# A change to a kernel

A Trainium2 kernel in raw Bass. Each change is traced through the code before it is run; then its result is given, and at the end why.

## The inputs

From the reference program:

~~~python
D_MODEL = 1024
BATCH = 1
SEQ = 256
DEPTH = 2
HEAD_DIM = 64
LRU_WIDTH = D_MODEL // 2
LRU_BLOCKS = LRU_WIDTH // HEAD_DIM
SB_HEADS = D_MODEL // 256
FOX_HEADS = D_MODEL // 256
SB_WIDTH = SB_HEADS * HEAD_DIM
FOX_WIDTH = FOX_HEADS * HEAD_DIM
D_MIX = LRU_WIDTH + SB_WIDTH + FOX_WIDTH
CONV_WIDTH = 4
LRU_C = 8.0
D_FF = 2816
Q_BLOCK = 128
N_SUB = 3
EPS = 1e-6
SPLIT_SIZES = (LRU_WIDTH, LRU_WIDTH,
               SB_WIDTH, SB_WIDTH, SB_WIDTH,
               FOX_WIDTH, FOX_WIDTH, FOX_WIDTH,
               FOX_HEADS)
N_IN = sum(SPLIT_SIZES)
SPLIT_POINTS = tuple(int(v) for v in np.cumsum(SPLIT_SIZES)[:-1])
CHUNK = 64
NEG_INF = -1e30
N_MIXERS = 4
GROUP_W = D_MODEL // N_MIXERS
D_MIX_2 = N_MIXERS * GROUP_W
POOL_WINDOWS = (2, 4, 8, 16)
N_POOL_GROUPS = len(POOL_WINDOWS)
POOL_GROUP = GROUP_W // N_POOL_GROUPS
CA_HEADS = GROUP_W // HEAD_DIM
CA_LEFT_CHUNKS = 8
CA_MAX_REL = 256
CA_REL_SIZE = CHUNK + CA_MAX_REL
SA_HEADS = GROUP_W // HEAD_DIM
def setup_inputs(seed=0):
    out = dict(first_inputs(seed))
    for name, value in second_inputs(seed + 1).items():
        if name != "x":
            out[name + "_2"] = value
    return out
def setup_inputs(seed=0):
    import zlib
    import numpy as np
    out = dict(_drawn_inputs(seed))
    spreads = {}
    factors = {'b_rgate': 8.0,
     'b_igate': 8.0,
     'g_mix_2': 3.311,
     'pool_scale_2': 4.66,
     'ca_rel_2': 2.877,
     'mla_g_cq_2': 8.0,
     'mla_g_ckv_2': 7.61,
     'g_group_2': 4.321,
     'g_ffn_2': 4.576}
    for name, (base, spread) in spreads.items():
        noise = np.random.default_rng([zlib.crc32(name.encode()), seed]).standard_normal(out[name].shape)
        drawn = base * np.exp(spread * noise) if base else spread * noise
        out[name] = jnp.asarray(drawn.astype(out[name].dtype))
    for name, factor in factors.items():
        out[name] = (out[name] * factor).astype(out[name].dtype)
    return out
~~~

## The kernel

This version passes the check below. Parts that the changes do not touch are left out, as marked.

~~~python
from contextlib import ExitStack
import numpy as np
import concourse.bass as bass
from concourse import mybir
F32 = mybir.dt.float32
F32R = mybir.dt.float32r
ALU = mybir.AluOpType
ACT = mybir.ActivationFunctionType
AX = mybir.AxisListType
D = 1024
S = 256
# ... lines 12 to 18 stand in the diff
NSLOT = 4
NSPLIT = 4
# ... lines 21 to 23 left out
def columns(spec):
    at, out = 0, {}
    for name, n in spec:
        out[name] = at
        at += n
    return out, at
CONST_SPEC = [("ident", 128), ("ones", 128), ("eps", 1), ("one", 1), ("bd", 128), ("ntri", 128), ("partner", 96), ("rev", 128), ("cos", 256), ("sin", 256),
              ("cnt", 512), ("causal", 128), ("nones", 128), ("chunk", 256), ("sbpos", 128), ("sb01", 128),
              ("onehot", 320)]
CONST, NCONST = columns(CONST_SPEC)
FIRST = CONST["bd"]
VEC_SPEC = [("gfinal", 8), ("t5", 4), ("lam", 8)]
for _l in range(2):
    VEC_SPEC += [(f"bada{_l}", 72), (f"gnorm{_l}", 24), (f"convw{_l}", 16), (f"convb{_l}", 4), (f"br{_l}", 4),
                 (f"bi{_l}", 4), (f"gmix{_l}", 8), (f"gqk{_l}", 2), (f"bf{_l}", 1),
                 (f"bmod{_l}", 48), (f"g2mix{_l}", 8), (f"gcq{_l}", 2), (f"gckv{_l}", 1),
                 (f"ggroup{_l}", 8), (f"gffn{_l}", 8), (f"wf{_l}", 32)]
VEC, NVEC = columns(VEC_SPEC)
SUBS = [("ffn", 0, 0), ("mix1", 0, 1), ("ffn", 0, 2), ("ffn", 1, 0), ("mix1", 1, 1), ("ffn", 1, 2),
        ("mix2", 0, 0), ("ffn", 0, 1), ("mix2", 1, 0), ("ffn", 1, 1)]
# ... lines 44 to 50 stand in the diff
TR0 = {1: 0, 4: 3, 6: 6, 8: 15}
MIX_AT = {1: 0, 4: 1, 6: 2, 8: 3}
PROJ0 = {1: 0, 4: 10, 6: 20, 8: 30}
ROUNDS = {"mix1": ((0, 1, 2, 3), (6, 7, 4, 5)), "mix2": ((6, 7, 0, 1, 4, 5), (2, 3))}
OTILES = {"mix1": ((6, 0), (6, 1), (4, 0), (4, 1)), "mix2": ((6, 0), (0, 0), (6, 1), (0, 1), (4, 0), (4, 1), (2, 0), (2, 1))}
OUT0 = {1: 0, 4: 4, 6: 8, 8: 16}
ADA_AT = {"mix1": (3, 5, 8), "mix2": (1, 2, 3)}
def ada_halves(n, t):
# ... lines 59 to 65 stand in the diff
def build(nc, A):
    ctx = ExitStack()
    with ctx:
        def sb(name, shape, dtype=F32):
            return ctx.enter_context(nc.sbuf_tensor(name, shape, dtype))
        def sem(name):
            return ctx.enter_context(nc.semaphore(name))
        PS = ctx.enter_context(nc.psum_tensor("PS", [128, 8, 512], F32))
        ring = sb("ring", [128, NSLOT, SLOT])
        X = sb("X", [128, KD, S])
        HH = sb("HH", [128, KD, S + 2], F32R)
        HL = sb("HL", [128, KD, S + 2], F32R)
        WH = sb("WH", [128, NSPLIT, HALF], F32R)
        WL = sb("WL", [128, NSPLIT, HALF], F32R)
# ... lines 80 to 86 stand in the diff
        SM_ = sb("SMALL", [128, 188])
        R = sb("R", [128, S])
        CB = sb("CB", [128, 2, D])
# ... lines 90 to 97 stand in the diff
        s_t5, s_toe_sa, s_toe_ca, s_out = sem("s_t5"), sem("s_toe_sa"), sem("s_toe_ca"), sem("s_out")
        s_hi, s_lo, s_half = sem("s_hi"), sem("s_lo"), sem("s_half")
        s_cload, s_cb, s_mod, s_shift = sem("s_cload"), sem("s_cb"), sem("s_mod"), sem("s_shift")
        s_astep, s_dstep = sem("s_astep"), sem("s_dstep")
        s_xr, s_xg, s_xgl, s_fss, s_frs, s_fa, s_fd = (sem("s_" + k) for k in ("xr", "xg", "xgl", "fss", "frs", "fa", "fd"))
        s_xt, s_x0, s_sq, s_ss, s_r = sem("s_xt"), sem("s_x0"), sem("s_sq"), sem("s_ss"), sem("s_r")
        s_xn, s_hh, s_hl = sem("s_xn"), sem("s_hh"), sem("s_hl")
        s_ab, s_yh, s_yl, s_psum, s_free, s_early = (sem("s_" + k) for k in ("ab", "yh", "yl", "psum", "free", "early"))
# ... lines 106 to 112 stand in the diff
        s_atr, s_apt, s_apv = sem("s_atr"), sem("s_apt"), sem("s_apv")
        s_gnsq, s_gnss, s_gnr = sem("s_gnsq"), sem("s_gnss"), sem("s_gnr")
        s_gny, s_gnh, s_gnl = sem("s_gny"), sem("s_gnh"), sem("s_gnl")
        s_u, s_gate, s_gelusq, s_gelup, s_sig, s_lrut, s_lrue = (sem("s_" + k) for k in (
            "u", "gate", "gelusq", "gelup", "sig", "lrut", "lrue"))
        s_om, s_mult, s_ylru = sem("s_om"), sem("s_mult"), sem("s_ylru")
        s_wf, s_fabs, s_fln, s_F = sem("s_wf"), sem("s_fabs"), sem("s_fln"), sem("s_F")
        s_fxsq, s_fxss, s_fxr, s_fox = sem("s_fxsq"), sem("s_fxss"), sem("s_fxr"), sem("s_fox")
        s_z, s_zl, s_zs, s_cum, s_ze, s_spv, s_fsel = (sem("s_" + k) for k in ("z", "zl", "zs", "cum", "ze", "spv", "fsel"))
        s_tk, s_relu, s_wsum, s_sel = sem("s_tk"), sem("s_relu"), sem("s_wsum"), sem("s_sel")
        s_savt, s_sav, s_krp, s_gcq, s_msq, s_mss, s_mr, s_rq, s_mn, s_rope, s_qkr = (sem("s_" + k) for k in (
            "savt", "sav", "krp", "gcq", "msq", "mss", "mr", "rq", "mn", "rope", "qkr"))
        s_mq, s_mk, s_mv, s_mkv, s_mlamask, s_zcak = (sem("s_" + k) for k in ("mq", "mk", "mv", "mkv", "mlamask", "zcak"))
        s_t5mm, s_t5c, s_pmix, s_poolmm = (sem("s_" + k) for k in ("t5mm", "t5c", "pmix", "poolmm"))
        s_o, s_oss, s_od, s_ot, s_oh, s_ol = (sem("s_" + k) for k in ("o", "oss", "od", "ot", "oh", "ol"))
        s_op2, s_xp = sem("s_op2"), sem("s_xp")
        def const(name, n=None, rows=128):
            n = n or dict(CONST_SPEC)[name]
            return CN[0:rows, CONST[name]:CONST[name] + n]
        def vec(name, i=0, n=1):
            return VC[:, VEC[name] + i:VEC[name] + i + n]
        ident, ones, bd, ntri, partner, rev, causal, nones = (const(n) for n in (
            "ident", "ones", "bd", "ntri", "partner", "rev", "causal", "nones"))
        eps = const("eps")
        one = const("one")
        chunk_of = (const("chunk")[:, 128:256], const("chunk")[:, 0:256])
        def v3(ap, a):
            return ap.rearrange("p (a s) -> p a s", a=a)
        def pair(b):
# ... lines 142 to 173 left out
        class Scratch:
            at = 0
# ... lines 176 to 194 left out
        Scratch.at = max(Scratch.at, 2 * NF * S + 1536)
# ... lines 196 to 204 left out
        Scratch.at = SCR_N - 512
        JK = scr(256)
        DG = [scr(128) for _ in range(2)]
        Scratch.at = 0
# ... lines 209 to 218 left out
        IW = v3(scr(16), 2)
        iq_at = Scratch.at
# ... lines 221 to 227 stand in the diff
        ROT = scr(512)
        U2 = v3(ROT, 2)
        MV = v3(scr(512), 2)
        SKI = scr(256)
        Scratch.at = max(Scratch.at, 2 * NF * S + 1536)
# ... lines 233 to 242 left out
        XG = v3(SCR[:, 13000:15048], KD)
# ... lines 244 to 249 left out
        def softmax_of(t):
            return v3(P_SM[t], 4)
        def softmax2_of(a, t):
            n = 128 * (t + 1)
            return P2_SM[a % 2][:, 0:4 * n].rearrange("p (h k) -> p h k", h=4)
# ... lines 255 to 261 left out
        def ends_in(n, u):
            kt = depth_of(n)
# ... lines 264 to 281 left out
        def out_bank2(n, r, c):
            banks = out_banks(n, r)
# ... lines 284 to 292 left out
        block = ctx.enter_context(nc.Block())
        @block.sync
        def _(e):
            e.dma_start(VC[:, :], A["vecs"]).then_inc(s_vec, 16)
            e.dma_start(CN[:, 0:FIRST], A["consts"][:, 0:FIRST]).then_inc(s_const, 16)
            crow = A["crow"]
            def spread_c(v):
                row = bass.AP(tensor=crow.tensor, offset=crow.offset + D * v, ap=[[0, 128], [1, D]])
                e.dma_start(CB[:, v, :], row).then_inc(s_cload, 16)
            spread_c(0)
            for p, (kind, i) in enumerate(loads):
# ... lines 304 to 309 left out
                if kind == "ada":
                    name, j = ada_source(i)
                    e.dma_start(ring[:, p % NSLOT, :], A[name][j]).then_inc(s_slot[p % NSLOT], 16)
# ... lines 313 to 315 left out
                if p == 2:
                    e.dma_start(x_rows, A["x"].rearrange("(t p) d -> p t d", p=128)).then_inc(s_xload, 16)
                if p == 13:
                    spread_c(1)
                if p == 14:
                    e.dma_start(CN[:, FIRST:], A["consts"][:, FIRST:]).then_inc(s_const_rest, 16)
            for g in range(2):
                for t, done in enumerate((s_fa, s_fd)):
                    e.wait_ge(done, g + 1)
                    e.dma_start(A["out"][128 * t:128 * t + 128, 512 * g:512 * g + 512],
# ... lines 326 to 328 left out
        def _(e):
            def toeplitz(dst, table, landed_sem):
                for c in range(4):
                    a, kt = 64 * (c % 2), c // 2
                    q0 = 64 * c - 128 * kt
                    src = bass.AP(tensor=table.tensor, offset=table.offset, ap=[[1, 64], [320, 4], [1, 256 - 64 * c]])
                    e.dma_start(dst[kt][a:a + 64, :, q0:], src).then_inc(landed_sem, 16)
# ... lines 336 to 338 left out
            for rows in (FQ[64:68, :, :], FK[96:100, :, :]):
                e.dma_start(rows.rearrange("p a s -> p (a s)"), A["onehead"]).then_inc(s_fsel, 16)
            def square_sums(m):
                for c in range(1, KD - 1):
# ... lines 343 to 345 left out
                    e.tensor_tensor(SQ[:, c, :], SQ[:, c - 1, :], SQ[:, c, :], ALU.add).then_inc(s_psum, 1)
            def softplus():
                z, x, s_, q_, p_ = SM_[:, 128:136], SM_[:, 136:144], SM_[:, 164:172], SM_[:, 172:180], SM_[:, 180:188]
                count = 0
                def step(ins):
                    nonlocal count
                    count += 1
                    ins.then_inc(s_pstep, 1)
                    e.wait_ge(s_pstep, count)
                def ts(out, a, c1, c2, op0, op1=None):
                    return e.tensor_scalar(out, a, c1, c2, op0) if op1 is None else e.tensor_scalar(out, a, c1, c2, op0, op1)
# ... lines 357 to 371 left out
                for l in range(2):
                    e.wait_ge(s_wfa, l + 1)
                    e.tensor_tensor(WFL[:, l, :], vec(f"wf{l}", 0, 32), WFH[:, l, :].bitcast(F32), ALU.subtract).then_inc(s_wfh, 1)
            softplus()
            for n, (kind, l, _) in enumerate(SUBS):
                if n > 0:
                    e.wait_ge(s_xn, 8 * n + 1)
                if kind == "mix1":
                    e.dma_start(SW1[:, :], A[f"gates{l}"]).then_inc(s_gates, 16)
                if kind == "mix2":
                    e.dma_start(SW2[:, 0:1536], A[f"mla{l}"]).then_inc(s_mlaw, 16)
                    e.dma_start(SW2[:, 1536:1792], A[f"poolw{l}"]).then_inc(s_poolw, 16)
                    row = A[f"pscale{l}"]
                    e.dma_start(PSR, bass.AP(tensor=row.tensor, offset=row.offset, ap=[[0, 128], [1, 256]])).then_inc(s_poolw, 16)
# ... lines 386 to 405 left out
        def _(e):
            def mm(out, lhsT, rhs, start=True, stop=True, skip=False):
                return e.matmul(out, lhsT, rhs, start=start, stop=stop, skip_group_check=skip)
            def cols(i, n, out, first):
                wh, wl = (v3(w, KD) for w in half_of(i))
# ... lines 411 to 432 left out
            def early(n, p, b):
                i = 2 * UNIT0[n] + p
                wh, wl = (v3(w, KD) for w in half_of(i))
# ... lines 436 to 470 left out
            def tokens(n, u, b, freed, between):
                e.wait_ge(s_proj, PROJ0[n] + freed)
                for i in range(2):
                    h = 2 * UNIT0[n] + 2 * u + i
                    wh, wl = (v3(w, 4) for w in half_of(h))
# ... lines 476 to 489 left out
            def turned_out(n, o):
                e.wait_ge(s_od, o + 1)
# ... lines 492 to 496 left out
            def out_round(n, r, between):
                ks, hr = ROUNDS[SUBS[n][0]][r], down_half(n) + r * len(ROUNDS[SUBS[n][0]][0])
                m8 = 8 * MIX_AT[n]
                for c in range(KD):
# ... lines 501 to 507 left out
                    for j, k in enumerate(ks):
                        i = len(ks) * c + j
                        h = hr + i // 8
                        wh, wl = (v3(w, KD) for w in half_of(h))
# ... lines 512 to 526 left out
                    for step in between.get(c, ()):
                        step()
            def turned_back(c):
                e.wait_ge(*((s_xg, c + 1) if c < KD - 1 else (s_xgl, 1)))
                for t in range(2):
                    last = e.transpose(PS[:, (6 if c < 4 else 0) + t, 128 * (c % 4):128 * (c % 4) + 128], XG[:, c, 128 * t:128 * t + 128], ident)
                if c % 4 == 3:
                    last.then_inc(s_xt, 1)
            def token_sums(c):
                e.wait_ge(s_sq, 8 * NSUB - 8 + c + 1)
                for t in range(2):
# ... lines 538 to 544 stand in the diff
                for i in range(KD * kt):
                    c, k, g = i // kt, i % kt, i % 8
                    h = h0 + i // 8
                    wh, wl = (v3(w, KD) for w in half_of(h))
                    if g == 0:
                        e.wait_ge(s_hi, h + 1)
                    if k == 0 and c >= len(banks):
                        e.wait_ge(s_x, 8 * n + c - len(banks) + 1)
# ... lines 553 to 563 stand in the diff
                        last.then_inc(s_op, 1)
                    if n == NSUB - 1 and k == kt - 1:
                        if c >= 2:
                            turned_back(c - 2)
                        if c == 6:
                            for b in range(5):
                                token_sums(b)
                if n == NSUB - 1:
                    turned_back(6)
                    token_sums(5)
                    token_sums(6)
                    token_sums(7)
                    turned_back(7)
            def ffn(n):
                j = FFN_AT[n]
                for f in range(NF):
                    if f >= 5:
                        e.wait_ge(s_glu, NF * j + f - 4)
                    for part in range(2):
                        if n > 0 and f < 2:
                            early(n, 2 * f + part, 2 + 2 * f + part)
# ... lines 585 to 591 stand in the diff
                def gate(i):
                    if i == 0:
# ... lines 594 to 609 left out
                def head_sums():
                    e.wait_ge(s_fxsq, l + 1)
                    e.wait_ge(s_fabs, l + 1)
                    for k in range(4):
                        last = mm(PS[:, 6 + k // 2, 256 * (k % 2):256 * (k % 2) + 256], bd, v3(FSQ, 4)[:, k, :])
                    last.then_inc(s_fxss, 1)
                def fox_score(t):
# ... lines 617 to 624 stand in the diff
                    last.then_inc(s_asc, 1)
                def fox_turn(t):
                    e.wait_ge(s_aex, a0 + t + 1)
                    for kt in range(t + 1):
                        r = t + kt
                        if r == 1:
                            e.wait_ge(s_gnr, l + 1)
                        if r == 2:
                            e.wait_ge(s_apt, r0 + 1)
                        for h in range(4):
                            last = e.transpose(PS[:, 6 + r % 2, 128 * h:128 * h + 128], softmax_of(t)[:, h, 128 * kt:128 * kt + 128], ident)
                        last.then_inc(s_atr, 1)
                def fox_values():
                    e.wait_ge(s_apt, r0 + 3)
                    e.wait_ge(s_proj, p0 + 9)
                    for t in range(2):
                        for h in range(4):
                            for kt in range(t + 1):
                                last = mm(PS[:, 6 + t, 64 * h:64 * h + 64], PT[:, t + kt, 128 * h:128 * h + 128],
                                          FXV[:, kt, 64 * h:64 * h + 64], start=kt == 0, stop=kt == t)
                        last.then_inc(s_apv, 1)
                def stick_scores(p):
                    e.wait_ge(s_aex, a0 + p + 1)
                    for h in (2 * p, 2 * p + 1):
                        z = PS[:, 2 + h, 0:384]
                        mm(z[:, 0:256], SBK[:, h, 0:128], SBQ[:, p, :], start=True, stop=False, skip=True)
                        last = mm(z[:, 256:384], SBK[:, h, 128:256], SBQ[:, p, 128:256], start=False, stop=False, skip=True)
                    last.then_inc(s_z, 1)
                def stick_sums(p):
                    e.wait_ge(s_zs, 2 * l + p + 1)
                    for h in (2 * p, 2 * p + 1):
# ... lines 656 to 663 stand in the diff
                    e.wait_ge(s_ze, 2 * l + 2)
                    e.wait_ge(s_proj, p0 + 10)
                    for h in range(4):
                        for kt in range(t + 1):
                            q = 128 * (t + kt)
# ... lines 669 to 714 left out
            def bias_of_distance():
                mm(PS[0:4, 7, 0:320], VC[0:32, VEC["t5"]:VEC["t5"] + 4], const("onehot", None, 32)).then_inc(s_t5mm, 1)
            def mixer2(n):
# ... lines 718 to 720 left out
                def latent(u, b, freed):
                    e.wait_ge(s_proj, p0 + freed)
                    out = PS[:, b, 0:256]
                    for i in range(2):
                        h = h0 + 2 * u + i
                        wh, wl = (v3(w, 4) for w in half_of(h))
# ... lines 727 to 734 left out
                def index_scores(t, g):
                    m = 128 * (t + 1)
                    per = 512 // m
# ... lines 738 to 740 left out
                    for j in range(per):
                        h = g * per + j
                        last = mm(PS[:, 4 + u % 2, m * j:m * j + m], IQ[:, h // 2, 128 * t:128 * t + 128], IK[:, h % 2, 0:m])
                    last.then_inc(s_tk, 1)
                def index_rows():
                    for t in range(2):
                        last = e.transpose(PS[:, 7, 128 * t:128 * t + 128], SKI[:, 128 * t:128 * t + 128], ident)
                    last.then_inc(s_savt, 1)
                def key_partner():
                    mm(PS[0:96, 3, 0:256], partner, SKI).then_inc(s_krp, 1)
                wn, wr, wp = v3(SW2[:, 0:512], 2), v3(SW2[:, 512:768], 2), v3(SW2[:, 768:1024], 2)
                wk, wv, pw = SW2[:, 1024:1280], SW2[:, 1280:1536], SW2[:, 1536:1792]
# ... lines 753 to 765 left out
                def latent_sums():
# ... lines 767 to 770 left out
                    mm(PS[:, 6, 0:256], ones, MSQ[:, 2, :]).then_inc(s_mss, 1)
# ... lines 772 to 784 left out
                def mla_score(a, t):
                    scores_free(a)
                    s3 = score_bank(n, 2, t)
# ... lines 788 to 795 left out
                def sa_score(a, t):
                    m = 128 * (t + 1)
                    scores_free(a)
                    e.wait_ge(s_sel, 2 * l + t + 1)
# ... lines 800 to 806 stand in the diff
                        last = toe(s3, t, h, TSA)
                    last.then_inc(s_asc, 1)
                def ca_score(a, t):
                    scores_free(a)
                    s3 = score_bank(n, 2, t)
# ... lines 812 to 815 left out
                def turn(a, t, r):
                    e.wait_ge(s_aex, a + 1)
                    for kt in range(t + 1):
                        if r + kt >= r0 + 2:
                            e.wait_ge(s_apt, r + kt - 1)
                        for h in range(4):
                            last = e.transpose(PS[:, 4 + (r + kt) % 2, 128 * h:128 * h + 128],
                                               softmax2_of(a, t)[:, h, 128 * kt:128 * kt + 128], ident)
                        last.then_inc(s_atr, 1)
                def attend(a, t, r, o, of):
                    e.wait_ge(s_apt, r)
                    if o > o0:
                        e.wait_ge(s_o, o)
                    for h in range(4):
                        for kt in range(t + 1):
                            last = mm(PS[:, 6, 64 * h:64 * h + 64], PT2[:, kt, 128 * h:128 * h + 128], of(kt, h),
# ... lines 832 to 911 left out
            e.wait_ge(s_const, 16)
            e.wait_ge(s_xload, 16)
            for rows, b in ((x_rows, 0), (xr_rows, 4)):
                if b == 4:
                    e.wait_ge(s_xr, 2)
                for c in range(KD):
                    for t in range(2):
                        q = 256 * (c % 2) + 128 * t
                        last = e.transpose(PS[:, b + c // 2, q:q + 128], rows[:, t, 128 * c:128 * c + 128], ident)
                    if c % 2:
                        last.then_inc(s_xt, 1)
# ... lines 923 to 928 stand in the diff
                    mixer2(n)
                else:
                    ffn(n)
# ... lines 932 to 935 left out
        def _(e):
            count = {"step": 0, "half": 0}
            def step(ins):
                count["step"] += 1
                ins.then_inc(s_astep, 1)
                e.wait_ge(s_astep, count["step"])
            def lnexp():
                e.preload_act_table_set(LNEXP)
            def hi_half(i):
# ... lines 945 to 951 left out
                e.activation(half_of(i)[0], slot_of(("unit", u))[:, w * (i % 2):w * (i % 2) + w], ACT.Copy).then_inc(s_hi, 1)
# ... lines 953 to 955 left out
            def gained(m, c):
# ... lines 957 to 961 left out
                e.activation(HH[:, c, 0:S], X[:, c, :], ACT.Copy, scale=AB[:, 8 * m + c:8 * m + c + 1]).then_inc(s_yh, 1)
            def square(m, c):
                e.activation(SQ[:, c, :], X[:, c, :], ACT.Square).then_inc(s_sq, 1)
# ... lines 965 to 978 left out
            def renewed(n, c):
# ... lines 980 to 985 left out
                if n + 1 == NSUB and c < KD - 1:
                    e.activation(XG[:, c, :], X[:, c, :], ACT.Copy, scale=vec("gfinal", c)).then_inc(s_xg, 1)
# ... lines 988 to 993 left out
            def ffn(n):
                j = FFN_AT[n]
                def rounded(f):
                    e.wait_ge(s_glu, NF * j + f + 1)
                    e.activation(AH[:, f, :], G6[:, 3 + f % 3, :], ACT.Copy).then_inc(s_ah, 1)
# ... lines 999 to 1007 left out
                for f in range(2 if n > 0 else 0, NF):
# ... lines 1009 to 1014 left out
                    if f == NF - 1:
                        hi_half(2 * (UNIT0[n] + NF + 1))
# ... lines 1017 to 1022 stand in the diff
                    e.activation(G6[:, f % 3, :], PS[:, up_bank(f), 0:256], ACT.Silu).then_inc(s_silu, 1)
                hi_half(2 * (UNIT0[n] + NF + 1) + 1)
                rounded(NF - 1)
# ... lines 1026 to 1042 left out
            def tile_out(n, o):
                at, t = OTILES[SUBS[n][0]][o - OUT0[n]]
# ... lines 1045 to 1049 left out
            def mixer1(n):
# ... lines 1051 to 1053 left out
                def projected(u, out, b, scale=1.0):
                    e.wait_ge(s_half, h0 + 2 * u + 2)
                    e.activation(out, pair(b), ACT.Copy, scale=scale).then_inc(s_proj, 1)
# ... lines 1057 to 1063 left out
                def stick_logs(p):
# ... lines 1065 to 1068 left out
                    e.activation(l_, l_, ACT.Ln, bias=one, scale=1.0).then_inc(s_zl, 1)
# ... lines 1070 to 1072 left out
                def exponents(t):
                    p3, s3, st = softmax_of(t), score_bank(n, (2, 4)[t], t), stat[t]
# ... lines 1075 to 1079 left out
                def by_keys(r):
                    e.wait_ge(s_atr, r0 + r + 1)
                    e.activation(PT[:, r, :], PS[:, 6 + r % 2, :], ACT.Copy).then_inc(s_apt, 1)
# ... lines 1083 to 1169 left out
            def mixer2(n):
# ... lines 1171 to 1182 left out
                def positive(t, g):
                    m = 128 * (t + 1)
                    per = 512 // m
# ... lines 1186 to 1189 left out
                def exponents2(a, t, scale, turns):
                    p3, s3, st = softmax2_of(a, t), score_bank(n, 2, t), stat[a % 2]
                    at = 4 if a < a0 + 2 else 0
# ... lines 1193 to 1347 left out
        def _(e):
            count = {"step": 0}
            def step(ins):
                count["step"] += 1
                ins.then_inc(s_dstep, 1)
                e.wait_ge(s_dstep, count["step"])
            def ts(out, a, s1, s2, op0, op1):
                return e.tensor_scalar(out, a, s1, s2, op0) if s2 is None else e.tensor_scalar(out, a, s1, s2, op0, op1)
            def tt(out, a, b, op):
                return e.tensor_tensor(out, a, b, op)
            def stt(out, a, s, b, op0, op1):
                return e.scalar_tensor_tensor(out=out, in0=a, scalar=s, in1=b, op0=op0, op1=op1)
            def lo_half(i):
# ... lines 1361 to 1364 left out
                wh, wl = half_of(i)
                e.wait_ge(s_hi, i + 1)
                tt(wl, slot_of(("unit", u))[:, w * (i % 2):w * (i % 2) + w], wh.bitcast(F32), ALU.subtract).then_inc(s_lo, 1)
# ... lines 1368 to 1386 left out
            def gains(m):
                g = vec(f"gnorm{m // 3}", 8 * (m % 3), 8) if m < 6 else vec((f"g2mix{(m - 6) // 2}", f"gffn{(m - 6) // 2}")[m % 2], 0, 8)
                e.wait_ge(s_mod, 12 * m + 8 if m > 0 else 4)
                stt(AB[:, 8 * m:8 * m + 8], MOD[:, 24 * m + 8:24 * m + 16], 1.0, g, ALU.add, ALU.mult).then_inc(s_ab, 1)
            def norm(m):
                e.wait_ge(s_r, m)
                for c in range(KD):
                    gain = AB[:, 8 * m + c:8 * m + c + 1]
                    stt(SQ[:, c, :], X[:, c, :], gain, R[:, :], ALU.mult, ALU.mult).then_inc(s_xn, 1)
# ... lines 1396 to 1407 left out
            def early(n, u, out):
# ... lines 1409 to 1412 left out
                tt(out, b[:, :, 0:S], R.rearrange("p (o s) -> p o s", o=1).to_broadcast([128, 2, S]), ALU.mult).then_inc(s_early, 1)
            def gates(n):
                gcol = MOD[:, 24 * n + 16:24 * n + 24]
                e.wait_ge(s_mod, 12 * n + 12)
                if n < 6 and SUBS[n][0] == "ffn":
                    step(ts(gcol, gcol, 1.0, 0.5, ALU.add, ALU.mult))
                elif n < 6:
                    step(ts(gcol, gcol, 1.0, None, ALU.add, None))
                if n + 1 < NSUB:
# ... lines 1422 to 1429 stand in the diff
                gates(n)
                first = NTICK[kind] - depth_of(n) // 2
                for t in range(first, NTICK[kind]):
                    if t > NF:
                        lo(UNIT0[n] + t + 1)
                    for c in ends_in(n, t - first):
                        residual(n, c)
                        if n == NSUB - 1 and c == KD - 1:
                            e.wait_ge(s_x, 8 * NSUB)
                            ts(XG[:, c, :], X[:, c, :], vec("gfinal", c), None, ALU.mult, None).then_inc(s_xgl, 1)
# ... lines 1440 to 1442 left out
            def ffn(n):
                j = FFN_AT[n]
                def product(f):
                    e.wait_ge(s_silu, NF * j + f + 1)
# ... lines 1447 to 1451 left out
                def remainder(f):
                    e.wait_ge(s_ah, NF * j + f + 1)
                    tt(AL[:, f, :], G6[:, 3 + f % 3, :], AH[:, f, :].bitcast(F32), ALU.subtract).then_inc(s_al, 1)
# ... lines 1455 to 1474 left out
                remainder(NF - 1)
                lo_half(2 * (UNIT0[n] + NF + 1) + 1)
                down(n)
            def diagonal(n, o):
                e.wait_ge(s_oss, o + 1)
                if o >= OUT0[n] + 2:
                    e.wait_ge(s_ot, o - 1)
                ts(DG[o % 2], ident, SM_[:, 114 + o % 2:115 + o % 2], None, ALU.mult, None).then_inc(s_od, 1)
            def tile_rest(n, o):
                at, t = OTILES[SUBS[n][0]][o - OUT0[n]]
                q = slice(128 * t, 128 * t + 128)
                e.wait_ge(s_oh, o + 1)
                for c in range(2):
                    last = stt(YL[:, at + c, q], PS[:, turn_bank(n, o), 256 + 128 * c:384 + 128 * c], vec(gains_of(n), at + c),
                               YH[:, at + c, q].bitcast(F32), ALU.mult, ALU.subtract)
                last.then_inc(s_ol, 1)
            def partial(n, c):
                e.wait_ge(*summed2(n, 0, c))
                stt(X[:, c, :], out_bank2(n, 0, c), MOD[:, 24 * n + 16 + c:24 * n + 17 + c], X[:, c, :], ALU.mult,
                    ALU.add).then_inc(s_xp, 1)
            def mixer1(n):
# ... lines 1496 to 1500 left out
                def conv(i):
# ... lines 1502 to 1507 left out
                    stt(U[:, i, :], LX[:, i, 0:256], VC[:, cw + i:cw + i + 1], U[:, i, :], ALU.mult, ALU.add).then_inc(s_u, 1)
# ... lines 1509 to 1516 left out
                def maxima(t):
                    e.wait_ge(s_asc, a0 + t + 1)
                    e.tensor_reduce(stat[t][:, 0:4], score_bank(n, (2, 4)[t], t), AX.X, ALU.max, negate=True).then_inc(s_amx, 1)
                def fox_tile(t):
# ... lines 1521 to 1524 left out
                    tt(v3(OT[t], 4), v3(PS[:, 6 + t, 0:256], 4),
                       st[:, 12:16].rearrange("p (h o) -> p h o", o=1).to_broadcast([128, 4, 64]), ALU.mult).then_inc(s_o, 1)
# ... lines 1527 to 1624 left out
                for c in range(KD):
                    e.wait_ge(*summed2(n, 1, c))
                    stt(X[:, c, :], out_bank2(n, 1, c), MOD[:, 24 * n + 16 + c:24 * n + 17 + c], X[:, c, :], ALU.mult,
                        ALU.add).then_inc(s_x, 1)
# ... lines 1629 to 1633 left out
            def mixer2(n):
# ... lines 1635 to 1649 left out
                def largest(t, rounds):
                    m = 128 * (t + 1)
                    m8 = stat[2 + t][:, 0:8]
                    for r in rounds:
# ... lines 1654 to 1657 left out
                        step(e.match_replace(WK[t][:, 0:m], m8, src, LOWEST))
                def selected(t):
# ... lines 1660 to 1666 stand in the diff
                    e.wait_ge(s_proj, p0 + 3)
                    tt(k1, SKI[96:128, :], cos[96:128, :], ALU.mult)
                    e.wait_ge(s_krp, l + 1)
                    step(tt(k2, PS[64:96, 3, 0:256], sin[64:96, :], ALU.mult))
                    tt(KH[64:96, :, :], k1.rearrange("p (o s) -> p o s", o=1).to_broadcast([32, 4, 256]),
                       k2.rearrange("p (o s) -> p o s", o=1).to_broadcast([32, 4, 256]), ALU.add).then_inc(s_qkr, 1)
                def query_turn():
                    cos, sin = const("cos"), const("sin")
# ... lines 1675 to 1682 left out
                def latent_norm():
                    e.wait_ge(s_mr, l + 1)
                    stt(CKV, CKV, vec(f"gckv{l}"), MSQ[:, 3, :], ALU.mult, ALU.mult).then_inc(s_mn, 1)
# ... lines 1686 to 1697 left out
                def attended2(a, o):
# ... lines 1699 to 1703 left out
                    tt(v3(OT[o % 4], 4), v3(PS[:, 6, 0:256], 4),
                       st[:, 12:16].rearrange("p (h o) -> p h o", o=1).to_broadcast([128, 4, 64]), ALU.mult).then_inc(s_o, 1)
# ... lines 1706 to 1853 left out
def constants():
# ... lines 1855 to 1870 left out
    cos, sin = np.cos(ang), np.sin(ang)
# ... lines 1872 to 1890 left out
    onehot = np.zeros((32, 320))
    onehot[bucket, np.arange(320)] = 1.0
    put("onehot", onehot)
    return c
def lay_out(a):
# ... lines 1896 to 1912 left out
    for l in range(2):
# ... lines 1914 to 1953 left out
        part, at = {}, 0
# ... lines 1955 to 1989 left out
def program(nc, arrays):
    A = {}
    for name, x in arrays.items():
        A[name] = nc.dram_tensor("in_" + name, x.shape, F32, kind="ExternalInput").ap()
    A["t5rel"] = nc.dram_tensor("t5rel", (4, 320), F32, kind="Internal").ap()
    A["out"] = nc.dram_tensor("out", (256, 1024), F32, kind="ExternalOutput").ap()
# ... lines 1996 to 2004 left out
~~~

## The check

Each version is built for the chip and then run in the instruction-level simulator with its race detector on. The run must end, and the outputs must be finite and agree with the reference within bounds. A version can fail by a data race, a semaphore race, a deadlock, NaN or inf, wrong values, a read of memory that it has not written, or a refusal by the build. The simulator fills memory that was never written with NaN and refuses most reads of bytes that still belong to an earlier tile.

## Change 1, to the kernel above

~~~diff
--- before.py
+++ after.py
@@ -12,7 +12,7 @@
 KD = 8
 NF = 22
 EPS = 1e-6
-BIG = 1.0e30
+BIG = 2.0 ** 100
 LOWEST = -3.0e38
 SLOT = 2048
 HALF = 1024
@@ -44,7 +44,7 @@
 NSUB = len(SUBS)
 NTICK = {"ffn": 33, "mix1": 14, "mix2": 14}
 FIRST_ADA = 8
-ADA_N = (21, 3, 20, 20, 3, 20, 3, 20, 2, 0)
+ADA_N = (22, 2, 20, 21, 0, 22, 0, 21, 0, 4)
 NADA = 120
 FFN_AT = {n: j for j, n in enumerate(n for n in range(NSUB) if SUBS[n][0] == "ffn")}
 ATT0 = {1: 0, 4: 2, 6: 4, 8: 10}
@@ -59,7 +59,8 @@
     first = FIRST_ADA + sum(ADA_N[:n])
     halves = range(2 * ADA_N[n])
     if SUBS[n][0] == "ffn":
-        at = [q for q in halves if 3 + q * (NTICK["ffn"] - 3) // len(halves) == t]
+        ticks = NF - 3 if n == NSUB - 1 else NTICK["ffn"] - 3
+        at = [q for q in halves if 3 + q * ticks // len(halves) == t]
     else:
         at = [q for q in halves if ADA_AT[SUBS[n][0]][q // 2] == t]
     return [(first + q // 2, q % 2) for q in at]
@@ -80,7 +81,10 @@
         WFH = sb("WFH", [128, 2, 32], F32R)
         WFL = sb("WFL", [128, 2, 32], F32R)
         SQ = sb("SQ", [128, KD, S])
+        cn_at = nc.sbuf_base
         CN = sb("CN", [128, NCONST])
+        identr, causalr, sbposr = (nc.alloc_sbuf_tensor_at(k + "r", [128, 128], F32R, offset=cn_at + 4 * CONST[k])
+                                   for k in ("ident", "causal", "sbpos"))
         VC = sb("VC", [128, NVEC])
         MOD = sb("MOD", [128, 240])
         AB = sb("AB", [128, 96])
@@ -90,8 +94,8 @@
         SCR_N = 22248
         scr_at = nc.sbuf_base
         SCR = sb("SCR", [128, SCR_N])
-        AH = nc.alloc_sbuf_tensor_at("AH", [128, NF, S], F32R, offset=scr_at)
-        AL = nc.alloc_sbuf_tensor_at("AL", [128, NF, S], F32R, offset=scr_at + 4 * NF * S)
+        AHL = nc.alloc_sbuf_tensor_at("AHL", [128, NF, 2, S], F32R, offset=scr_at)
+        AH, AL = AHL[:, :, 0, :], AHL[:, :, 1, :]
         s_slot = [sem(f"s_slot{i}") for i in range(NSLOT)]
         s_const, s_const_rest, s_vec, s_xload = sem("s_const"), sem("s_const_rest"), sem("s_vec"), sem("s_xload")
         s_gates, s_mlaw, s_poolw = sem("s_gates"), sem("s_mlaw"), sem("s_poolw")
@@ -106,7 +110,7 @@
         s_pstep, s_lamr = sem("s_pstep"), sem("s_lamr")
         s_silu, s_glu, s_ah, s_al = sem("s_silu"), sem("s_glu"), sem("s_ah"), sem("s_al")
         s_op, s_x = sem("s_op"), sem("s_x")
-        s_lam, s_lame, s_wfa = sem("s_lam"), sem("s_lame"), sem("s_wfa")
+        s_lam, s_lame, s_wfa, s_exact = sem("s_lam"), sem("s_lame"), sem("s_wfa"), sem("s_exact")
         s_prep, s_wfh, s_zero1, s_zero2 = sem("s_prep"), sem("s_wfh"), sem("s_zero1"), sem("s_zero2")
         s_proj = sem("s_proj")
         s_asc, s_amx, s_aex = sem("s_asc"), sem("s_amx"), sem("s_aex")
@@ -221,7 +225,9 @@
         IQ = v3(scr(1088)[:, 0:1024], 4)
         PW, P2 = v3(SCR[:, iq_at:iq_at + 544], 2), v3(SCR[:, iq_at + 544:iq_at + 1088], 2)
         SC = [scr(128), scr(256)]
+        wk_at = scr_at + 4 * Scratch.at
         WK = [scr(128), scr(256)]
+        WKR = [nc.alloc_sbuf_tensor_at(f"WKR{t}", [128, 128 * (t + 1)], F32R, offset=wk_at + 512 * t) for t in range(2)]
         CQ = v3(scr(512), 2)
         CAQ = CQ
         CKV = scr(256)
@@ -538,7 +544,7 @@
                     last = mm(PS[:, 2, t:t + 1], SQ[:, c, 128 * t:128 * t + 128], one, start=c == 0 and t == 0, stop=c == KD - 1, skip=True)
                 if c == KD - 1:
                     last.then_inc(s_fss, 1)
-            def out_proj(n, xh, xl, ready):
+            def out_proj(n, ready):
                 kt = depth_of(n)
                 h0 = down_half(n)
                 banks = (4, 5, 0, 1, 2, 3)
@@ -553,11 +559,15 @@
                     if c == 0:
                         ready(k)
                     out = PS[:, banks[c % len(banks)], 0:256]
-                    mm(out, wh[:, g, :], xh(k), start=k == 0, stop=False)
-                    mm(out, wh[:, g, :], xl(k), start=False, stop=False)
+                    if c < KD - 1:
+                        both = PS[:, banks[c % len(banks)], :]
+                        mm(both, wh[:, g, :], AHL[:, k, :, :].rearrange("p a s -> p (a s)"), start=k == 0, stop=k == kt - 1, skip=True)
+                    else:
+                        mm(out, wh[:, g, :], AH[:, k, :], start=k == 0, stop=False)
+                        mm(out, wh[:, g, :], AL[:, k, :], start=False, stop=False)
                     if g == 0:
                         e.wait_ge(s_lo, h + 1)
-                    last = mm(out, wl[:, g, :], xh(k), start=False, stop=k == kt - 1)
+                    last = mm(out, wl[:, g, :], AH[:, k, :], start=False, stop=k == kt - 1, skip=c < KD - 1)
                     if g == 7:
                         last.then_inc(s_half, 1)
                     elif k == kt - 1:
@@ -585,7 +595,7 @@
                         else:
                             cols(2 * (UNIT0[n] + f) + part, n, PS[:, up_bank(f), 256 * part:256 * part + 256],
                                  f == (2 if n > 0 else 0) and part == 0)
-                out_proj(n, lambda k: AH[:, k, :], lambda k: AL[:, k, :], lambda k: e.wait_ge(s_al, NF * j + k + 1))
+                out_proj(n, lambda k: e.wait_ge(s_al, NF * j + k + 1))
             def mixer1(n):
                 l = SUBS[n][1]
                 a0, r0, p0, o0 = ATT0[n], TR0[n], PROJ0[n], OUT0[n]
@@ -617,8 +627,8 @@
                     s3 = score_bank(n, (2, 4)[t], t)
                     per = 4 // (t + 1)
                     for h in range(0, 4, per):
-                        mm(s3[:, h:h + per, 128 * t:128 * t + 128], ident,
-                           causal.rearrange("p (o k) -> p o k", o=1).to_broadcast([128, per, 128]), start=True, stop=False, skip=True)
+                        mm(s3[:, h:h + per, 128 * t:128 * t + 128], identr[:, :],
+                           causalr[:, :].rearrange("p (o k) -> p o k", o=1).to_broadcast([128, per, 128]), start=True, stop=False, skip=True)
                     for h in range(4):
                         last = mm(s3[:, h, :], FQ[0:100, h, 128 * t:128 * t + 128], FK[0:100, h, 0:128 * (t + 1)],
                                   start=False, stop=True, skip=True)
@@ -656,8 +666,8 @@
                         c, s_ = PS[:, 2 + h, 0:384], SBS[p][:, h % 2, :]
                         mm(c, ntri, s_, start=False, stop=False, skip=True)
                         mm(c[:, 128:256], nones, s_[:, 256:384], start=False, stop=False, skip=True)
-                        last = mm(v3(c, 3)[:, 0:3:2, :], ident,
-                                  const("sbpos").rearrange("p (o k) -> p o k", o=1).to_broadcast([128, 2, 128]),
+                        last = mm(v3(c, 3)[:, 0:3:2, :], identr[:, :],
+                                  sbposr[:, :].rearrange("p (o k) -> p o k", o=1).to_broadcast([128, 2, 128]),
                                   start=False, stop=True, skip=True)
                     last.then_inc(s_cum, 1)
                 def stick_values(t):
@@ -800,7 +810,7 @@
                     s3 = score_bank(n, 2, t)
                     for h in range(0, 4, 512 // m):
                         per = 512 // m
-                        mm(s3[:, h:h + per, :], ident, WK[t][:, 0:m].rearrange("p (o k) -> p o k", o=1).to_broadcast([128, per, m]),
+                        mm(s3[:, h:h + per, :], identr[:, :], WKR[t][:, :].rearrange("p (o k) -> p o k", o=1).to_broadcast([128, per, m]),
                            start=True, stop=False, skip=True)
                     for h in range(4):
                         mm(s3[:, h, :], SAQ[:, h // 2, 128 * t:128 * t + 128], SAK[:, h % 2, 0:m], start=False, stop=False, skip=True)
@@ -923,6 +933,7 @@
             for n, (kind, l, _) in enumerate(SUBS):
                 if n == 1:
                     e.wait_ge(s_const_rest, 16)
+                    e.wait_ge(s_exact, 3)
                 if kind == "mix1":
                     mixer1(n)
                 elif kind == "mix2":
@@ -1017,6 +1028,9 @@
                     if n == 0 and f == 16:
                         e.wait_ge(s_cload, 32)
                         e.activation(CB[:, 1, :], CB[:, 1, :], ACT.Silu).then_inc(s_cb, 1)
+                        e.wait_ge(s_const_rest, 16)
+                        for exact, k in ((identr, "ident"), (causalr, "causal"), (sbposr, "sbpos")):
+                            e.activation(exact[:, :], const(k), ACT.Copy).then_inc(s_exact, 1)
                     if f >= 3:
                         e.wait_ge(s_al, NF * j + f - 2)
                     e.wait_ge(s_half, 2 * (UNIT0[n] + f) + 2)
@@ -1422,8 +1436,10 @@
                     gains(n + 1)
             def residual(n, c):
                 e.wait_ge(*summed(n, c))
-                banks = (4, 5, 0, 1, 2, 3)
-                stt(X[:, c, :], PS[:, banks[c % 6], 0:256], MOD[:, 24 * n + 16 + c:24 * n + 17 + c], X[:, c, :], ALU.mult,
+                b = (4, 5, 0, 1, 2, 3)[c % 6]
+                if c < KD - 1:
+                    step(stt(X[:, c, :], PS[:, b, 256:512], MOD[:, 24 * n + 16 + c:24 * n + 17 + c], X[:, c, :], ALU.mult, ALU.add))
+                stt(X[:, c, :], PS[:, b, 0:256], MOD[:, 24 * n + 16 + c:24 * n + 17 + c], X[:, c, :], ALU.mult,
                     ALU.add).then_inc(s_x, 1)
             def down(n):
                 kind = SUBS[n][0]
@@ -1660,7 +1676,7 @@
                     m = 128 * (t + 1)
                     wk = WK[t][:, 0:m]
                     step(tt(wk, wk, SC[t][:, 0:m], ALU.not_equal))
-                    ts(wk, wk, BIG, -BIG, ALU.mult, ALU.add).then_inc(s_sel, 1)
+                    ts(WKR[t][:, :], wk, BIG, -BIG, ALU.mult, ALU.add).then_inc(s_sel, 1)
                 def key_turn():
                     cos, sin = const("cos"), const("sin")
                     k1, k2 = ROT[64:96, 0:256], ROT[64:96, 256:512]
~~~

### Trace

1. The diff, hunk by hunk.
- `BIG` goes from 1e30 to 2**100.
- `ADA_N` is redistributed.
- `ada_halves` spreads the last ffn over `NF - 3` ticks.
- `identr`, `causalr` and `sbposr` are F32R views of `CN`.
- `AHL` [128, 22, 2, 256] replaces the separate `AH` and `AL`.
- `s_exact` is a new semaphore.
- `WKR` holds F32R views of `WK`.
- `out_proj` writes 512 columns per bank for c < 7.
- The mask matmuls of fox, stick and sa use the F32R views.
- PE waits `s_exact` 3 at n == 1, and ACT makes three copies at n == 0, f == 16.
- `residual` reads two PSUM halves for c < 7.
- `selected` writes `WKR`.

2. Does the ada total still reach 120? The old sum is 21+3+20+20+3+20+3+20+2+0 = 112. The new one is 22+2+20+21+0+22+0+21+0+4 = 112. With `FIRST_ADA` 8, both give 120.

3. Is each MOD group ready when waited for? The new cumulative counts after n = 0..9 are 30, 32, 52, 73, 73, 95, 95, 116, 116, 120. `gains(n + 1)` waits for 12(n+1)+8: 20, 32, 44, 56, 68, 80, 92, 104, 116 for n = 0..8. Each count reaches its need, exactly at n=1 and n=8. `gates(n)` waits for 12n+12: at n=8 that is 108 against 116, and at n=9 it is 120 against 120.

4. At n=9 the eight halves fall at 3 + q*19//8 = 3, 5, 7, 10, 12, 14, 17, 19. All precede tick 22, and `down` calls `gates(n)` after the up ticks, so its wait for 120 has its producers ahead of it. For 44 halves over 30 ticks a tick gets at most two, as with 42 halves before. For n=1, `q // 2` is 0 or 1, inside `ADA_AT`. Empty mixers give an empty list.

5. Constant views. `CONST` gives ident 0, causal 1762 and sbpos 2274, each 128 wide. `cn_at` is taken just before `CN`. The tensors ahead of it have sizes of 32-byte multiples (HH is 8256 bytes, WFH 256), so `sbuf_base` is the start of `CN` even if starts are rounded. Byte offsets 7048 and 9096 are multiples of 4, which the Trainium skill's SBUF page requires for a 4-byte operand.

6. Who writes these bytes before the F32R reads? The ACT copies run in place after `e.wait_ge(s_const_rest, 16)`. The ident part comes from the first DMA: PE waited `s_const` 16, and ACT waited on PE's later `s_half`, so it has landed. The CN rest is issued at p == 14, before the loads that f=16 needs, so the new ACT wait closes no cycle. Could PE still be reading ident when ACT writes it? The initial transposes precede the n=0 matmuls whose `s_half` ACT awaited, and matmuls complete in order. PE then waits for `s_exact` 3 before n=1. DVE reads ident in `diagonal` behind `s_oss`, in mixers only, long after the copies.

7. Values: 0 and 1 survive F32R rounding, and a power of two does also. `selected` gives 1*BIG-BIG = 0 and 0*BIG-BIG = -2**100, both exact, and the latter still sinks a score below any softmax weight. The bodies that fill causal and sbpos are left out.

8. `WKR`: `wk_at = scr_at + 4 * Scratch.at`. WK[0] takes 128 words, so WK[1] starts 512 bytes on, and `512 * t` matches. Does `scr_at` equal the base of SCR? The words from CN to CB are 2850+504+240+96+188+256+2048 = 6182, not a multiple of 8; if starts were rounded after `sbuf_base` is read, the view could shift. The printed lines show no such rounding, and this remains the builder's matter. The preceding `step(tt(wk...))` waits before the in-place `ts`, and `s_sel` orders PE's read.

9. `AHL` fills 22*2*256 = 11264 words, the same range as the old pair. `AH[:, f, :]` and `AL[:, f, :]` remain 256 wide and disjoint. The moving operand `AHL[:, k, :, :]` flattens to 512 contiguous elements, the maximum moving width and one full bank.

10. Does the sum come out right? For c=0, k=0 the start matmul clears the bank's bits and overwrites 512 columns: wh*ah low, wh*al high. `wl` times `AH` adds to the low half with start False. k=1..21 add to both halves. The early stop on `both` at k=21 clears nothing, since the PSUM page says last_mm behaves as 0; the final low-half add carries `skip`. c=7 (bank 5) puts all three products into the low half, and `residual(7)` reads only that. The total is wh*ah + wh*al + wl*ah everywhere.

11. Are both halves read before reuse? c=6 returns to bank 4 after waiting for `s_x` 8n+1, c=7 to bank 5 after 8n+2. `s_x` is raised by the second `stt`; the first is completed by `step`. Both read one PSUM input and one SBUF input, and the `step` closes the read-after-write on X.

12. Is `al` ready for the wide matmul? At c=0 each k calls `ready(k)`, which waits for `s_al` NF*j+k+1. `remainder` follows `s_ah`, so both parts are present. Bank 4 at c=0, k=0: `ready(0)` covers only unit 0. PE at f=21 waits for products 0..16, so five up banks are in flight; whether bank 4 is among them rests on `up_bank`, left out. The old start matmul used that same bank and cleared its bits, so a collision with `silu` or with the product's read would already have been there before the change. From c=1 all `s_al` waits have passed.

13. Last sub: `turned_back(4)` at c=6 writes bank 0 after `s_xg` 5, hence after residual 4, past residual 2, which read bank 0. `token_sums` writes bank 2 after square 0 at least; it is called after the c=6 matmuls, whose bank 2 use was c=4. Its first wait is `s_sq` 73, and `turned_back(4)` earlier in PE order has already waited for renewed chunk 4, past both reads of bank 2. `turned_back(5)` writes banks 0 and 1 after chunk 5.

14. Weighing: no fault is found. The riskiest new access is `residual`'s read of columns 256:512, closed by `summed`, by `step`, and by `s_x` before reuse. What remains is the unseen `up_bank` and the base of the `WKR` alias. The forecast is a pass.

Verdict before the run: it passes the check (chance of passing: 80 in 100).

### Result

The version was refused by the build.

~~~text
AssertionError: SBUF tensor causalr_50 offset=122504 not aligned to 32
  line 2018, in kernel: program(nc, arrays)
  line 2012, in program: build(nc, A)
  line 86, in build: identr, causalr, sbposr = (nc.alloc_sbuf_tensor_at(k + "r", [128, 128], F32R, offset=cn_at + 4 * CONST[k])
  line 86, in <genexpr>: identr, causalr, sbposr = (nc.alloc_sbuf_tensor_at(k + "r", [128, 128], F32R, offset=cn_at + 4 * CONST[k])
~~~

## Trying a fix

The build refuses `causalr` because its byte offset 122504 is not a multiple of 32. The widths in `CONST_SPEC` before `causal` sum to 1762 words, so `cn_at + 4 * CONST[k]` adds 7048 bytes, which leaves 8 over. `cn_at` is 122504 - 7048 = 115456, a multiple of 32, so `ident` passed. `sbpos`, at word 2274 and byte 9096, also leaves 8 and would be refused next. The change's new views set this off; plain slices of `CN` carried no such demand. Both columns need starts divisible by eight words. Six unused words after `cnt` give 1768 and 2280, and the layout stays shared by host and kernel. `WKR` has the same demand through `wk_at`, whose `Scratch.at` rests on left-out lines, so it is rounded up there.

~~~diff
--- before.py
+++ after.py
@@ -29,5 +29,5 @@
     return out, at
 CONST_SPEC = [("ident", 128), ("ones", 128), ("eps", 1), ("one", 1), ("bd", 128), ("ntri", 128), ("partner", 96), ("rev", 128), ("cos", 256), ("sin", 256),
-              ("cnt", 512), ("causal", 128), ("nones", 128), ("chunk", 256), ("sbpos", 128), ("sb01", 128),
+              ("cnt", 512), ("pad", 6), ("causal", 128), ("nones", 128), ("chunk", 256), ("sbpos", 128), ("sb01", 128),
               ("onehot", 320)]
 CONST, NCONST = columns(CONST_SPEC)
@@ -226,4 +226,5 @@
         PW, P2 = v3(SCR[:, iq_at:iq_at + 544], 2), v3(SCR[:, iq_at + 544:iq_at + 1088], 2)
         SC = [scr(128), scr(256)]
+        Scratch.at += -Scratch.at % 8
         wk_at = scr_at + 4 * Scratch.at
         WK = [scr(128), scr(256)]
~~~

`causalr` and `sbposr` now start 7072 and 9120 bytes into `CN`, both multiples of 32, and `WKR` starts at a rounded word. `CN` grows by 24 bytes, to 11424, itself a multiple of 32. The rounding before `WK` adds at most seven words, which could strain a full scratch area. The left-out body of `constants` likely places columns by name and accepts an unused entry. A fault in the rest of the change, such as the unseen `up_bank`, may still surface. Chance of passing: 74 in 100.

The patched version read memory that it had not written, or went out of bounds.

~~~text
RuntimeError: Attempt to read data for sbuf tensor CN (id: 15) accessed memory that's potentially conflicting with
  - identr_49 (line 86, 
~~~

### A second try, on top of the first

The first fault is gone: the views are built, and a run now shows a fault the alignment refusal hid. The message, cut after `line 86,`, refuses a read through `CN` of bytes that belong to `identr`. At n == 0, f == 16 the ACT copy writes `identr` over the `ident` columns of `CN`, which changes their owner. Later `diagonal`, `fox_turn`, `turn` and `turned_back` still read `ident` as a slice of `CN`. The change's in-place copy set this off. Every later reader has to name the tensor that wrote the bytes last, while the opening transposes, which run before the copy, must keep the `CN` slice. Rebinding `ident` once also reaches uses in left-out lines. `causal` gets the same binding; `sbpos` already has only `sbposr` as its printed later reader. About 160 bytes likely remain, too few for separate tensors.

~~~diff
--- before.py
+++ after.py
@@ -138,4 +138,5 @@
         ident, ones, bd, ntri, partner, rev, causal, nones = (const(n) for n in (
             "ident", "ones", "bd", "ntri", "partner", "rev", "causal", "nones"))
+        ident, causal = identr[:, :].bitcast(F32), causalr[:, :].bitcast(F32)
         eps = const("eps")
         one = const("one")
@@ -929,5 +930,5 @@
                     for t in range(2):
                         q = 256 * (c % 2) + 128 * t
-                        last = e.transpose(PS[:, b + c // 2, q:q + 128], rows[:, t, 128 * c:128 * c + 128], ident)
+                        last = e.transpose(PS[:, b + c // 2, q:q + 128], rows[:, t, 128 * c:128 * c + 128], const("ident"))
                     if c % 2:
                         last.then_inc(s_xt, 1)
~~~

After the copy, every use of `ident` and `causal` by name reads through the tensor that wrote the bytes, and the opening transposes read `CN` while it still owns them. The F32 view leaves bits and operand dtype as they were. The risk is a left-out line that reads `ident` before the copy, or reads one of the three constants through `const` after it. A similar ownership fault at `WKR`, or the unseen `up_bank`, could also surface. Chance of passing: 77 in 100.

The patched version passed the check.

The run confirms both patches together, though not on a chip. The padding cures the refused offsets. The rebinding only satisfies the check's account of ownership: `ident` and `causal` name the same bytes at the same addresses. Nothing of the change is given up, at the cost of six unused columns. "About 160 bytes likely remain" and the covered uses rest on left-out lines.

## Why change 1 failed

The rule comes from the message: as called here, `alloc_sbuf_tensor_at` takes only offsets that are multiples of 32 bytes. The Trainium skill's SBUF page asks only that an operand start at a multiple of its element size, so the allocator is stricter than that page. Before the change these constants were slices of `CN`, and no tensor was placed inside it.

The second rule showed in the first try's run. The simulator assigns bytes to the tensor through which they were last written, and refuses most reads through another tensor laid over them. The ACT copy reads `const(k)` before it writes, so it passes; a later read of the same bytes through `CN` does not. Before the change no second tensor was laid over `CN`, so both writes and reads named it. In the patched version the opening transposes use `const("ident")`, ahead of the copy, and later uses of the name `ident` go through `identr`.

On a chip. The build refuses this version, so no program exists and nothing reaches a chip.

The trace in hindsight. Step 5 went wrong. It worked out the right offsets, "Byte offsets 7048 and 9096 are multiples of 4", and closed the matter with the operand rule of the SBUF page. That rule governs an access, while the call in question places a tensor; whether the allocator asks for more was assumed.

The printed code gave a hint. `offset=scr_at` and `4 * NF * S` = 22528 bytes were both in the earlier version, and 22528 is a multiple of 32, whereas the new offsets inside `CN` follow one-column entries.

Step 6 asked in which order `ident` is written and read, and its answer holds. It did not ask through which tensor. It even names the read in `diagonal` after the copies, which is one of the reads through `CN` that the ownership rule forbids.

Step 8 saw that 6182 words is not a multiple of 8. With `cn_at` aligned and no padding, `scr_at` would be 24 bytes past a multiple of 32, and the earlier `AH` placed there would be refused. Padding between tensors is therefore implied. The first build stopped before it reached the `WKR` lines, so that doubt did not decide the case.

To carry over. When a change places a tensor with `alloc_sbuf_tensor_at` inside another, take each byte offset modulo 32, and look for one-column entries ahead of it in the packed layout. Element alignment of the operand does not satisfy this builder's check. Then list the reads of the shared bytes that follow a write through the new tensor: until those bytes are written again through another tensor, let each name the new one, since the simulator refuses most reads that do not, even where the bytes are unchanged and the order is sound.
